# Expert-weight prefetch: a third lent chunk, with the SBUF layout repacked around it (softmax statistics, expert output buffer, arena size)

A Trainium2 kernel in raw Bass, reviewed for correctness before it was run.

## The reference

~~~python
import math
import jax, jax.numpy as jnp
from jax import lax
import numpy as np
D_MODEL = 1024
BATCH = 1
SEQ = 256
DEPTH = 1
GRID_W = 64
MEM_LEN = 256
MEM_HEADS = 4
MEM_HEAD_DIM = 128
HEAD_DIM = 64
NA_HEADS = 8
NA_WIN_ROWS = 8
NA_WIN_COLS = 16
DIL_GROUPS = ((128, 1), (512, 4), (2048, 16))
DIL_HEADS_PER_GROUP = 4
DIL_HEADS = DIL_HEADS_PER_GROUP * len(DIL_GROUPS)
DIL_BLOCK = 128
T5_BUCKETS = 32
T5_MAX_DIST = 1024
N_EXPERTS = 32
TOP_K = 4
D_FF = D_MODEL
SWIGLU_ALPHA = 1.702
SWIGLU_LIMIT = 7.0
MOE_BLOCK = 128
RMS_EPS = 1e-6
NEG_INF = -1e30
N_BRANCH = 3
WIDTH_A = NA_HEADS * HEAD_DIM
WIDTH_B = DIL_HEADS * HEAD_DIM
WIDTH_B_OUT = DIL_HEADS_PER_GROUP * HEAD_DIM
WIDTH_C = MEM_HEADS * MEM_HEAD_DIM
IN_COLS = 3 * WIDTH_A + 3 * WIDTH_B + WIDTH_C + N_BRANCH * D_MODEL
kernel_name = "hybrid_gated_na_dilated_mem_moe_encoder"
def rms_norm(x, g):
    xf = x.astype(jnp.float32)
    y = xf * lax.rsqrt(jnp.mean(xf * xf, axis=-1, keepdims=True) + RMS_EPS)
    return (y * g.astype(jnp.float32)).astype(x.dtype)
def neighbourhood_attention(q, k, v, rpb):
    B, S, H, dh = q.shape
    rows = S // GRID_W
    wr = min(NA_WIN_ROWS, rows)
    wc = NA_WIN_COLS
    qg = q.reshape(B, rows, GRID_W, H, dh)
    kg = k.reshape(B, rows, GRID_W, H, dh)
    vg = v.reshape(B, rows, GRID_W, H, dh)
    col = jnp.arange(GRID_W)
    col_start = jnp.clip(col - wc // 2, 0, GRID_W - wc)
    col_idx = col_start[:, None] + jnp.arange(wc)[None, :]
    dc = col_idx - col[:, None]
    scale = dh ** -0.5
    def one_row(r):
        rs = jnp.clip(r - wr // 2, 0, rows - wr)
        k_rows = lax.dynamic_slice_in_dim(kg, rs, wr, axis=1)
        v_rows = lax.dynamic_slice_in_dim(vg, rs, wr, axis=1)
        k_win = k_rows[:, :, col_idx]
        v_win = v_rows[:, :, col_idx]
        q_r = lax.dynamic_index_in_dim(qg, r, axis=1, keepdims=False)
        s = jnp.einsum('bqhd,bnqchd->bhqnc', q_r, k_win).astype(jnp.float32) * scale
        dr = rs + jnp.arange(wr) - r
        bias = rpb[:, dr[None, :, None] + NA_WIN_ROWS - 1, dc[:, None, :] + NA_WIN_COLS - 1]
        s = s + bias[None].astype(jnp.float32)
        p = jax.nn.softmax(s.reshape(B, H, GRID_W, wr * wc), axis=-1)
        p = p.reshape(B, H, GRID_W, wr, wc).astype(v.dtype)
        return jnp.einsum('bhqnc,bnqchd->bqhd', p, v_win)
    out = lax.map(one_row, jnp.arange(rows))
    return out.transpose(1, 0, 2, 3, 4).reshape(B, S, H * dh)
def t5_bucket(rel):
    half = T5_BUCKETS // 2
    max_exact = half // 2
    ret = jnp.where(rel > 0, half, 0)
    n = jnp.abs(rel)
    nf = jnp.maximum(n, 1).astype(jnp.float32)
    large = max_exact + (jnp.log(nf / max_exact) / math.log(T5_MAX_DIST / max_exact)
                         * (half - max_exact)).astype(jnp.int32)
    large = jnp.minimum(large, half - 1)
    return ret + jnp.where(n < max_exact, n, large)
def dilated_group_attention(q, k, v, t5_bias, window, dil):
    B, S, H, dh = q.shape
    half = (window // 2) // dil
    L = S // dil
    def split(t):
        return t.reshape(B, L, dil, H, dh).transpose(0, 2, 1, 3, 4)
    qs, ks, vs = split(q), split(k), split(v)
    nb = -(-L // DIL_BLOCK)
    Lp = nb * DIL_BLOCK
    nk = DIL_BLOCK + 2 * half
    qs = jnp.pad(qs, ((0, 0), (0, 0), (0, Lp - L), (0, 0), (0, 0)))
    kp = jnp.pad(ks, ((0, 0), (0, 0), (half, Lp - L + half), (0, 0), (0, 0)))
    vp = jnp.pad(vs, ((0, 0), (0, 0), (half, Lp - L + half), (0, 0), (0, 0)))
    key_idx = jnp.arange(nb)[:, None] * DIL_BLOCK + jnp.arange(nk)[None, :]
    kb = kp[:, :, key_idx]
    vb = vp[:, :, key_idx]
    qb = qs.reshape(B, dil, nb, DIL_BLOCK, H, dh)
    s = jnp.einsum('brnqhd,brnkhd->brnhqk', qb, kb).astype(jnp.float32) * (dh ** -0.5)
    qi = jnp.arange(nb)[:, None] * DIL_BLOCK + jnp.arange(DIL_BLOCK)[None, :]
    ki = key_idx - half
    rel = ki[:, None, :] - qi[:, :, None]
    valid = (jnp.abs(rel) <= half) & (ki[:, None, :] >= 0) & (ki[:, None, :] < L)
    bias = t5_bias[t5_bucket(rel * dil)].astype(jnp.float32)
    s = s + bias.transpose(0, 3, 1, 2)[None, None]
    s = jnp.where(valid[None, None, :, None], s, NEG_INF)
    lse = jax.nn.logsumexp(s, axis=-1)
    p = jnp.exp(s - lse[..., None]).astype(v.dtype)
    o = jnp.einsum('brnhqk,brnkhd->brnqhd', p, vb)
    o = o.reshape(B, dil, Lp, H, dh)[:, :, :L].transpose(0, 2, 1, 3, 4).reshape(B, S, H, dh)
    lse = lse.transpose(0, 1, 2, 4, 3).reshape(B, dil, Lp, H)[:, :, :L]
    lse = lse.transpose(0, 2, 1, 3).reshape(B, S, H)
    return o, lse
def dilated_mixture(q, k, v, t5_bias):
    B, S, _, dh = q.shape
    G = DIL_HEADS_PER_GROUP
    outs, lses = [], []
    for gi, (window, dil) in enumerate(DIL_GROUPS):
        sl = slice(gi * G, (gi + 1) * G)
        o, l = dilated_group_attention(q[:, :, sl], k[:, :, sl], v[:, :, sl],
                                       t5_bias[:, sl], window, dil)
        outs.append(o)
        lses.append(l)
    w = jax.nn.softmax(jnp.stack(lses, axis=0), axis=0).astype(q.dtype)
    o = jnp.sum(w[..., None] * jnp.stack(outs, axis=0), axis=0)
    return o.reshape(B, S, G * dh)
def memory_attention(q, mk, mv):
    B, S, H, dh = q.shape
    s = jnp.einsum('bshd,bmhd->bhsm', q, mk).astype(jnp.float32) * (dh ** -0.5)
    p = jax.nn.softmax(s, axis=-1).astype(mv.dtype)
    return jnp.einsum('bhsm,bmhd->bshd', p, mv).reshape(B, S, H * dh)
def moe_ffn(h, router_w, router_b, w_gu, b_gu, w_dn, b_dn):
    N, D = h.shape
    logits = (h @ router_w).astype(jnp.float32) + router_b.astype(jnp.float32)
    top_val, top_idx = lax.top_k(logits, TOP_K)
    top_w = jax.nn.softmax(top_val, axis=-1)
    A = N * TOP_K
    e_flat = top_idx.reshape(-1)
    tok_flat = jnp.repeat(jnp.arange(N, dtype=jnp.int32), TOP_K)
    w_flat = top_w.reshape(-1)
    order = jnp.argsort(e_flat)
    e_sorted = e_flat[order]
    counts = jnp.bincount(e_flat, length=N_EXPERTS)
    starts = jnp.cumsum(counts) - counts
    padded = (counts + MOE_BLOCK - 1) // MOE_BLOCK * MOE_BLOCK
    pad_ends = jnp.cumsum(padded)
    pad_starts = pad_ends - padded
    dest = pad_starts[e_sorted] + (jnp.arange(A) - starts[e_sorted])
    n_slots = (-(-A // MOE_BLOCK)) * MOE_BLOCK + N_EXPERTS * MOE_BLOCK
    n_blocks = n_slots // MOE_BLOCK
    slot_tok = jnp.zeros((n_slots,), jnp.int32).at[dest].set(tok_flat[order])
    slot_w = jnp.zeros((n_slots,), h.dtype).at[dest].set(w_flat[order].astype(h.dtype))
    block_expert = jnp.minimum(
        jnp.searchsorted(pad_ends, jnp.arange(n_blocks) * MOE_BLOCK, side='right'), N_EXPERTS - 1)
    xs = h[slot_tok].reshape(n_blocks, MOE_BLOCK, D)
    def expert_block(args):
        xb, e = args
        gu = xb @ w_gu[e] + b_gu[e]
        g = jnp.minimum(gu[:, :D_FF], SWIGLU_LIMIT)
        u = jnp.clip(gu[:, D_FF:], -SWIGLU_LIMIT, SWIGLU_LIMIT)
        a = (u + 1.0) * (g * jax.nn.sigmoid(SWIGLU_ALPHA * g))
        return a @ w_dn[e] + b_dn[e]
    ys = lax.map(expert_block, (xs, block_expert)).reshape(n_slots, D)
    return jnp.zeros_like(h).at[slot_tok].add(ys * slot_w[:, None])
def setup_inputs(seed: int = 0) -> dict:
    key = jax.random.key(seed)
    ks = jax.random.split(key, 24)
    f32 = jnp.float32
    nrm = lambda k, shape, s: jax.random.normal(k, shape, f32) * s
    L = DEPTH
    return {
        "x": nrm(ks[0], (BATCH, SEQ, D_MODEL), 1.0),
        "mem": nrm(ks[1], (BATCH, MEM_LEN, D_MODEL), 1.0),
        "attn_norm_g": 1.0 + nrm(ks[2], (L, D_MODEL), 0.02),
        "mem_norm_g": 1.0 + nrm(ks[3], (L, D_MODEL), 0.02),
        "w_in": nrm(ks[4], (L, D_MODEL, IN_COLS), D_MODEL ** -0.5),
        "w_mem_kv": nrm(ks[5], (L, D_MODEL, 2 * WIDTH_C), D_MODEL ** -0.5),
        "na_rpb": nrm(ks[6], (L, NA_HEADS, 2 * NA_WIN_ROWS - 1, 2 * NA_WIN_COLS - 1), 0.2),
        "t5_rel_bias": nrm(ks[7], (T5_BUCKETS, DIL_HEADS), 0.2),
        "w_branch_a": nrm(ks[8], (L, WIDTH_A, D_MODEL), WIDTH_A ** -0.5),
        "w_branch_b": nrm(ks[9], (L, WIDTH_B_OUT, D_MODEL), WIDTH_B_OUT ** -0.5),
        "w_branch_c": nrm(ks[10], (L, WIDTH_C, D_MODEL), WIDTH_C ** -0.5),
        "w_out": nrm(ks[11], (L, D_MODEL, D_MODEL), D_MODEL ** -0.5),
        "ffn_norm_g": 1.0 + nrm(ks[12], (L, D_MODEL), 0.02),
        "router_w": nrm(ks[13], (L, D_MODEL, N_EXPERTS), D_MODEL ** -0.5),
        "router_b": nrm(ks[14], (L, N_EXPERTS), 0.01),
        "expert_w_gate_up": nrm(ks[15], (L, N_EXPERTS, D_MODEL, 2 * D_FF), D_MODEL ** -0.5),
        "expert_b_gate_up": nrm(ks[16], (L, N_EXPERTS, 2 * D_FF), 0.02),
        "expert_w_down": nrm(ks[17], (L, N_EXPERTS, D_FF, D_MODEL), D_FF ** -0.5),
        "expert_b_down": nrm(ks[18], (L, N_EXPERTS, D_MODEL), 0.02),
        "final_norm_g": 1.0 + nrm(ks[19], (D_MODEL,), 0.02),
    }
def reference(x, mem, attn_norm_g, mem_norm_g, w_in, w_mem_kv, na_rpb, t5_rel_bias,
              w_branch_a, w_branch_b, w_branch_c, w_out, ffn_norm_g, router_w, router_b,
              expert_w_gate_up, expert_b_gate_up, expert_w_down, expert_b_down, final_norm_g):
    B, S, D = x.shape
    M = mem.shape[1]
    split_points = list(np.cumsum([WIDTH_A, WIDTH_A, WIDTH_A, WIDTH_B, WIDTH_B, WIDTH_B, WIDTH_C])[:])
    for l in range(DEPTH):
        h = rms_norm(x, attn_norm_g[l])
        proj = h @ w_in[l]
        qa, ka, va, qb, kb, vb, qc, gate_logits = jnp.split(proj, split_points, axis=-1)
        qa = qa.reshape(B, S, NA_HEADS, HEAD_DIM)
        ka = ka.reshape(B, S, NA_HEADS, HEAD_DIM)
        va = va.reshape(B, S, NA_HEADS, HEAD_DIM)
        qb = qb.reshape(B, S, DIL_HEADS, HEAD_DIM)
        kb = kb.reshape(B, S, DIL_HEADS, HEAD_DIM)
        vb = vb.reshape(B, S, DIL_HEADS, HEAD_DIM)
        qc = qc.reshape(B, S, MEM_HEADS, MEM_HEAD_DIM)
        gates = jax.nn.sigmoid(gate_logits.astype(jnp.float32)).astype(x.dtype)
        gates = gates.reshape(B, S, N_BRANCH, D)
        m = rms_norm(mem, mem_norm_g[l])
        mk, mv = jnp.split(m @ w_mem_kv[l], 2, axis=-1)
        mk = mk.reshape(B, M, MEM_HEADS, MEM_HEAD_DIM)
        mv = mv.reshape(B, M, MEM_HEADS, MEM_HEAD_DIM)
        y_a = neighbourhood_attention(qa, ka, va, na_rpb[l]) @ w_branch_a[l]
        y_b = dilated_mixture(qb, kb, vb, t5_rel_bias) @ w_branch_b[l]
        y_c = memory_attention(qc, mk, mv) @ w_branch_c[l]
        merged = gates[:, :, 0] * y_a + gates[:, :, 1] * y_b + gates[:, :, 2] * y_c
        x = x + merged @ w_out[l]
        h = rms_norm(x, ffn_norm_g[l])
        y = moe_ffn(h.reshape(B * S, D), router_w[l], router_b[l], expert_w_gate_up[l],
                    expert_b_gate_up[l], expert_w_down[l], expert_b_down[l])
        x = x + y.reshape(B, S, D)
    return rms_norm(x, final_norm_g)
_drawn_inputs = setup_inputs
def setup_inputs(seed=0):
    import zlib
    import numpy as np
    out = dict(_drawn_inputs(seed))
    spreads = {}
    factors = {'mem_norm_g': 5.021,
     'expert_b_gate_up': 5.124,
     'expert_b_down': 5.932,
     'final_norm_g': 8.055,
     'na_rpb': 2.867,
     't5_rel_bias': 6.426,
     'router_b': 3.416}
    for name, (base, spread) in spreads.items():
        noise = np.random.default_rng([zlib.crc32(name.encode()), seed]).standard_normal(out[name].shape)
        drawn = base * np.exp(spread * noise) if base else spread * noise
        out[name] = __import__('jax').numpy.asarray(drawn.astype(out[name].dtype))
    for name, factor in factors.items():
        out[name] = (out[name] * factor).astype(out[name].dtype)
    return out
~~~

## The kernel before

This version passed the check below.

Parts that the change does not touch are left out, as marked.

~~~python
import math
from contextlib import ExitStack
import numpy as np
import concourse.bass as bass
from concourse import mybir
F32 = mybir.dt.float32
F32R = mybir.dt.float32r
I32 = mybir.dt.int32
ALU = mybir.AluOpType
ACT = mybir.ActivationFunctionType
AX_X = mybir.AxisListType.X
P = 128
D = 1024
KC = D // P
S = 256
T = S // P
MEM = 256
GRID_W, WIN_COLS, WIN_ROWS = 64, 16, 8
NA_HEADS, HD = 8, 64
DIL = (1, 4, 16)
DIL_WINDOW = (128, 512, 2048)
GROUP_HEADS = 4
DIL_HEADS = GROUP_HEADS * len(DIL)
MEM_HEADS, MEM_HD = 4, 128
T5_BUCKETS, T5_MAX_DIST = 32, 1024
EXPERTS, TOP_K = 32, 4
ALPHA, LIMIT, EPS = 1.702, 7.0, 1e-6
NEG = -1e30
SENTINEL = -3e38
REPLACED = -3.2e38
NO_SLOT = 4096.0
BLK = 64
CHUNK = 2048
RING = 20
FRONT_RING = 6
SPLIT_SLOT = 6
SCORE_SLOT = 8
SECOND_SPLIT_SLOT = 10
FRONT_SLOT = 12
FRONT_WORK = 22784
LATE_PARTS = (39, 41)
IMAGES = 3
EXPERT_CHUNKS = 12
MAX_OVERFLOW = S * TOP_K // BLK
REL = 2 * S
IMG = 2 * P + 2
SLOTS_W = 256
FRONT = ([("mem", i) for i in range(4)] + [("in", i) for i in (15, 16)] + [("in", i) for i in range(15)]
         + [("in", i) for i in range(17, 21)]
         + [("branch_a", 0), ("in", 25), ("in", 26), ("branch_a", 1), ("in", 27), ("branch_c", 0), ("in", 28),
            ("branch_c", 1), ("in", 21), ("branch_b", 0), ("in", 22), ("in", 23), ("in", 24)]
         + [("out", i) for i in range(4)])
NF = len(FRONT)
OUT0 = NF - 4
LAST_A, ONLY_B = FRONT.index(("branch_a", 1)), FRONT.index(("branch_b", 0))
WIDE = (("mem", 2), ("in", 4), ("in", 12), ("in", 17), ("in", 19), ("in", 25))
WIDE_FIRST = [i for i, chunk in enumerate(FRONT) if chunk in WIDE]
WIDE_LAST = [i + 1 for i in WIDE_FIRST]
assert all(FRONT[i + 1] == (FRONT[i][0], FRONT[i][1] + 1) for i in WIDE_FIRST)
PLAIN = [sum(not kind.startswith("branch") for kind, _ in FRONT[:i]) for i in range(NF + 1)]
MERGE_BANK = (6, 7, 2, 3)
UNITS = [("C", 0, 0), ("C", 1, 0)] + [("A", j, 0) for j in range(4)] + [("B", j, g) for j in range(2) for g in range(3)]
NU = len(UNITS)
OUTPUT_OF = [0, 1, 2, 3, 4, 5, 6, 6, 6, 7, 7, 7]
LAST_OF_B = (8, 11)
SCALE_AT = {2: 0, 3: 1, 4: 2, 5: 3, 6: 4, 7: 5, 8: 6, 11: 7}
TURN_LAG, PV_LAG = 3, 4
WARM = 18
STEP_AFTER = {6: 0, 7: 1, 10: 2, 11: 3, 12: 4, 13: 5, 18: 6, 19: 7, 20: 8, 22: 9, 23: 10, 24: 11, 27: 12, 28: 13, 29: 14,
              30: 15}
T5_STORE_AFTER = 11
STEP_SLOT = {s: i for i, s in STEP_AFTER.items()}
DOWN_BIAS_AT = {9: (0, 0), 10: (0, 1), 11: (1, 0), 12: (1, 1)}
IMAGE_AFTER = {u: 9 if u < 2 + IMAGES else STEP_SLOT[u - IMAGES] + FRONT_RING for u in range(2, NU)}
EARLY_AFTER = {36: 0, 38: 4, 39: 6, 40: 8, 41: 10}
FIRST_LAP = {2: 38, 12: 38, 14: 40, 18: 41, 16: NF}
FIRST_LONG = 4
LENT_TO = 5
LENT = (EXPERT_CHUNKS * LENT_TO + 2, EXPERT_CHUNKS * LENT_TO + 3)
QK_DONE, QKV_DONE = {"C": 6, "A": 10, "B": 18}, {"C": 6, "A": 12, "B": 21}
QKT = {0: 0, 1: 2, 2: 4, 3: 6, 6: 8, 7: 10, 8: 12, 9: 14, 10: 16, 11: 18, 15: 20, 16: 22}
V_COL = {4: 0, 5: 256, 12: 512, 13: 768, 14: 1024}
Q_SCALE = {0: HD ** -0.5, 1: HD ** -0.5, 6: HD ** -0.5, 7: HD ** -0.5, 8: HD ** -0.5,
           15: MEM_HD ** -0.5, 16: MEM_HD ** -0.5}
GATE_BRANCH = {**{i: (1, i - 17) for i in range(17, 21)}, **{i: (0, i - 25) for i in range(25, 29)},
               **{i: (1, i - 21) for i in range(21, 25)}}
def own_parity(u):
    kind, _, g = UNITS[u]
    return kind == "B" and g > 0
def image_rows(u):
    kind, j, g = UNITS[u]
# ... lines 92 to 98 left out
PART_PAIRS = ((0, 0), (1, 0), (0, 1))
def output_blocks(o):
    kind, j, _ = UNITS[last_unit_of(o)]
    return {"C": (20 + 2 * j, 2), "A": (j, 1), "B": (16 + j, 1)}[kind]
def gate_up_chunk(n):
    return EXPERT_CHUNKS * n - 4 if n else 0
def down_chunk(n):
    return gate_up_chunk(n + 1) + KC if n + 1 < EXPERTS else EXPERT_CHUNKS * EXPERTS - 4
def transfers():
    short, long, down = [(j, 2) for j in range(0, KC, 2)], [(0, 4), (4, 4)], [(KC, 2), (KC + 2, 2)]
    end_down = [(KC, 2), (KC + 2, 1), (KC + 3, 1)]
    order = [(0, *t) for t in short]
    for n in range(1, EXPERTS):
        lent = [(0, 4), (4, 2), (6, 1), (7, 1)]
        order += [(n, *t) for t in (lent if n == LENT_TO else long if FIRST_LONG <= n < EXPERTS - 1 else short)]
        order += [(n - 1, *t) for t in (down if n < EXPERTS - 1 else end_down)]
    order += [(EXPERTS - 1, *t) for t in end_down]
    c, out = 0, {}
    for e, j, m in order:
        out[c] = (e, j, m)
        c += m
    return out
TRANSFERS = transfers()
def last_unit_of(o):
    return max(u for u in range(NU) if OUTPUT_OF[u] == o)
def build(nc, t):
    w_in = t["w_in"].rearrange("l (k p) c -> (l p) k c", p=P)
    w_mem = t["w_mem_kv"].rearrange("l (k p) c -> (l p) k c", p=P)
    w_out = t["w_out"].rearrange("l (k p) c -> (l p) k c", p=P)
    w_br = {b: t[f"w_{b}"].rearrange("l (k p) c -> (l p) k c", p=P) for b in ("branch_a", "branch_b", "branch_c")}
    w_gu = t["expert_w_gate_up"].rearrange("l e (p a) c -> (l e) p (a c)", p=P)
    w_dn = t["expert_w_down"].rearrange("l e (k p a) c -> (l e) p k (a c)", p=P, a=4)
    b_gu = t["expert_b_gate_up"]
    na_rows = t["na_rows"]
    t5_scratch = nc.dram_tensor("t5_scratch", [DIL_HEADS, REL], F32, kind="Internal").ap()
    with ExitStack() as ctx:
        def sb(name, shape, dt=F32):
            return ctx.enter_context(nc.sbuf_tensor(name, shape, dt))
        def sem(name):
            return ctx.enter_context(nc.semaphore(name))
        ident = sb("ident", [P, P])
        g_rows = sb("g_rows", [4 * KC, P])
        g_cols = sb("g_cols", [P, 4 * KC])
        eps = sb("eps", [P, 1])
        x = sb("x_tokens", [P, T, D])
        xn = sb("x_normed", [P, T, D])
        hHL = sb("h_T_parts", [P, 2, KC, S], F32R)
        h_at = nc.sbuf_base - 2 * KC * S * 4
        until_ranked = sb("until_ranked", [P, 512])
        rw = until_ranked[:, 0:KC * EXPERTS].rearrange("p (k e) -> p k e", k=KC)
        earlier, ones = until_ranked[:, 256:256 + P], until_ranked[:, 256 + P:512]
        rb = sb("router_b_sb", [P, EXPERTS])
        stack4 = sb("stack4", [P, EXPERTS])
        pick_raw = sb("pick_raw", [P, 2, EXPERTS + 1])
        sumsq = sb("sumsq", [P, 4, T])
        rstd = sb("rstd", [P, 4, T])
        row_max = sb("row_max", [P, NU, 4])
        neg_max = sb("neg_max", [P, 8, 4])
        exp_sum = sb("exp_sum", [P, NU, 4])
        inv_sum = sb("inv_sum", [P, 8, 4])
        ovf = sb("ovf", [P, MAX_OVERFLOW + 1], I32)
        b_tmp = sb("b_tmp", [P, 2, 4])
        base = -(-nc.sbuf_base // 64) * 64
        FRONT0, MOE0 = FRONT_SLOT * CHUNK, RING * CHUNK
        arena = nc.alloc_sbuf_tensor_at("arena", [P, FRONT0 + FRONT_WORK], F32, offset=base)
        ring = arena[:, 0:RING * CHUNK].rearrange("p (r c) -> p r c", r=RING)
        def split_at(name, at, *dims):
            return nc.alloc_sbuf_tensor_at(name, [P, *dims], F32R, offset=base + 4 * at)
        def area(off, *dims):
            n = int(np.prod(dims))
            assert off + n <= FRONT0 + FRONT_WORK
            flat = arena[:, off:off + n]
            if len(dims) == 2:
                return flat.rearrange("p (a b) -> p a b", a=dims[0])
            if len(dims) == 3:
                return flat.rearrange("p (a b c) -> p a b c", a=dims[0], b=dims[1])
            if len(dims) == 4:
                return flat.rearrange("p (a b c d) -> p a b c d", a=dims[0], b=dims[1], c=dims[2])
            return flat
        pT = area(FRONT0, 2, 2, 2, S)
        image = area(FRONT0 + 2048, IMAGES, 2, IMG)
        na_mask = area(FRONT0 + 2048 + IMAGES * 2 * IMG, 4, GRID_W // 2)
        v = area(FRONT0 + 4352, T, 1280)
        mv = area(FRONT0 + 6912, T, MEM_HEADS * MEM_HD)
        qkT = area(FRONT0 + 8192, 24, S)
        mkT = area(FRONT0 + 14336, MEM_HEADS, MEM)
        gates = area(FRONT0 + 16384, T, D)
        onehot = area(FRONT0 + 4352, REL)[0:T5_BUCKETS + 3, :]
        t5_in = area(FRONT0 + 4864, DIL_HEADS)[0:T5_BUCKETS + 3, :]
        mem_raw = area(FRONT0, T, D)
        mem_n = area(FRONT0 + 16384, T, D)
        t5_rows = area(FRONT0 + 16384, REL)[0:DIL_HEADS, :]
        scores = ring[:, SCORE_SLOT:SCORE_SLOT + 2, :].rearrange("p a (b h t k) -> p (a b) h t k", b=2, h=2, t=2)
        w_parts = [split_at("w_parts", SPLIT_SLOT * CHUNK, 2, CHUNK), split_at("w_parts_odd", SECOND_SPLIT_SLOT * CHUNK, 2, CHUNK)]
        qkP = split_at("attention_parts", FRONT0 + 8192, 24, S)
        mkP = split_at("memory_parts", FRONT0 + 14336, MEM_HEADS, MEM)
        mergedHL = split_at("merged_T_parts", FRONT0 + 18688, 2, KC, S)
        mHL = split_at("mem_T_parts", FRONT0 + 8192, 2, KC, MEM)
        late_parts = nc.alloc_sbuf_tensor_at("late_parts", [P, 2, CHUNK], F32R, offset=h_at)
        def parts_at(i):
            return late_parts[:] if i in LATE_PARTS else w_parts[i % 2][:]
# ... lines 200 to 204 left out
        XT = nc.alloc_sbuf_tensor_at("gathered_T", [P, 2, KC, 2 * BLK], F32, offset=h_at)
        bias_raw = nc.alloc_sbuf_tensor_at("bias_raw", [P, 2, 512], F32, offset=h_at + 4 * 2 * KC * 2 * BLK)
        bias_parts = nc.alloc_sbuf_tensor_at("bias_parts", [P, 2, 512], F32R, offset=h_at + 4 * (2 * KC * 2 * BLK + 2 * 512))
        place = [MOE0]
        def moe(*dims):
            at = place[0]
            place[0] += int(np.prod(dims))
            return area(at, *dims)
        x1T = area(MOE0, KC, S)
        sq_tmp = xn[:, :, 0:SLOTS_W]
        P_pair, PW = moe(T, 2 * BLK), moe(T, 2 * BLK)
        WT = moe(2, S)
        ends_le = area(place[0], MAX_OVERFLOW, EXPERTS)
        gate_c, up_c = moe(512), moe(512)
        iota, part_sums = moe(BLK), moe(T, 4)
        assert place[0] <= FRONT0 + 18688
        router_parts = area(place[0], S)
        sig = moe(512)
        y_sb, aT = moe(512), moe(4, P)
        wT_sel = moe(S)[0:EXPERTS, :]
        pick = split_at("pick", place[0], 2, 2 * BLK)
        moe(2 * 2 * BLK)
        until_routed = area(place[0], 512)
        logits, top8, replaced = moe(T, 40), moe(T, 8), moe(T, 40)
        mask, neg_top = moe(T, EXPERTS), moe(T)
        prob, prob_m, w_sum, w_inv = moe(T, EXPERTS), moe(T, EXPERTS), moe(T), moe(T)
        tmp_a, tmp_b, count = moe(T, EXPERTS), moe(T, EXPERTS), moe(EXPERTS)
        w_sel, keys = moe(T, EXPERTS), moe(T, EXPERTS + 4)
        okeys = moe(T, EXPERTS)
        extra, ends = moe(EXPERTS), moe(EXPERTS)
        ovf_f = moe(MAX_OVERFLOW)
        final_g, far_iota, b_dn = x[:, 0, :], x[:, 1, :], x[0:EXPERTS, 1, :]
        final = xn[:]
        ps = ctx.enter_context(nc.psum_tensor("ps", [P, 8, 512], F32))
        landed = [sem(f"landed{i}") for i in range(RING)]
        lent_in = {c: sem(f"lent_in{c}") for c in LENT}
        sums_open = sem("sums_open")
        first_in, t5_in_done, consts_in = sem("first_in"), sem("t5_in_done"), sem("consts_in")
        mem_in = [sem(f"mem_in{i}") for i in range(T)]
        x_in = sem("x_in")
        t5_saved = sem("t5_saved")
        image_in = [sem(f"image_in{i}") for i in range(IMAGES)]
        iota_in, b_dn_in, final_g_in = sem("iota_in"), sem("b_dn_in"), sem("final_g_in")
        branch_evac = sem("branch_evac")
# ... lines 249 to 276 left out
        gate_ready, gu_drained, sig_ready = sem("gate_ready"), sem("gu_drained"), sem("sig_ready")
        prod_ready, act_ready = sem("prod_ready"), sem("act_ready")
        aT_ps, aT_ready, y_ready = sem("aT_ps"), sem("aT_ready"), sem("y_ready")
        sums_done = sem("sums_done")
        final_ready, half_squares, half_mean = sem("final_ready"), sem("half_squares"), sem("half_mean")
        dve_chain = sem("dve_chain")
        eps_ready = sem("eps_ready")
        block = ctx.enter_context(nc.Block())
        def front_landed(eng, i):
            eng.wait_ge(landed[i % FRONT_RING], 16 * (i // FRONT_RING + 1))
        def ring_slot(c):
            return (c + SCORE_SLOT) % RING
        def front_fills(r):
            return len(range(r, NF, FRONT_RING)) if r < FRONT_RING else 0
        x_flat = x[:].rearrange("p t c -> p (t c)")
        bias_flat = bias_raw[:].rearrange("p b c -> p (b c)")
        lent_pieces = {LENT[0]: [bias_flat[:, 0:512], bias_flat[:, 512:1024], until_ranked[:], until_routed],
                       LENT[1]: [x_flat[:, 512 * i:512 * (i + 1)] for i in range(4)]}
        def piece(c, i):
            return lent_pieces[c][i] if c in LENT else ring[:, ring_slot(c), 512 * i:512 * (i + 1)]
        def fills_through(c):
            return front_fills(ring_slot(c)) + sum(ring_slot(b) == ring_slot(c) for b in TRANSFERS if b <= c and b not in LENT)
        ALL_CHUNKS = EXPERTS * EXPERT_CHUNKS
        def overflow_fills(j):
            return front_fills(ring_slot(j)) + sum(ring_slot(c) == ring_slot(j) for c in TRANSFERS if c not in LENT) + 1
        def by_row(dst, tt):
            return dst[:, tt, :].rearrange("p (a q) -> p a q", a=KC)
        def rows_of(src, tt):
            return src[:, tt, :].rearrange("p (q a) -> p a q", a=KC)
        def bcast(ap, axis, n):
            dims = [list(d) for d in ap.ap]
            return bass.AP(ap.tensor, ap.offset, dims[:axis] + [[0, n]] + dims[axis:])
        def reversed_tiles(ap):
            dims = [list(d) for d in ap.ap]
            step, n = dims[-1]
            return bass.AP(ap.tensor, ap.offset + (P - 1) * step, dims[:-1] + [[P * step, n // P], [-step, P]])
        def output_parts(o):
            b, n = output_blocks(o)
# ... lines 315 to 321 left out
        def _(sp):
            def load_weights(e, j, m, r):
                if j < KC:
                    src = w_gu[bass.ds(e, 1), :, j * CHUNK:(j + m) * CHUNK].rearrange("o p c -> (o p) c")
                else:
                    first = (j - KC) % 2 * CHUNK
                    src = w_dn[bass.ds(e, 1), :, (j - KC) // 2, first:first + m * CHUNK].rearrange("o p c -> (o p) c")
                sp.dma_start(ring[:, r:r + m, :].rearrange("p r c -> p (r c)"), src).then_inc(landed[r], 16)
            for tt in range(T):
# ... lines 331 to 333 left out
            for i in range(NF):
# ... lines 335 to 359 left out
                if i in EARLY_AFTER:
                    if i == 36:
                        sp.wait_ge(pv_done, NU)
                    if i == 38:
                        sp.wait_ge(branch_evac, 4)
                    if i == 40:
                        sp.wait_ge(chunk_used, ONLY_B + 1)
                    c = EARLY_AFTER[i]
                    load_weights(*TRANSFERS[c], ring_slot(c))
                if i == FRONT_RING - 1:
                    sp.dma_start(na_mask[:], t["na_mask"]).then_inc(consts_in, 16)
# ... lines 371 to 373 left out
                    sp.dma_start(rw, t["router_w"].rearrange("l (k p) e -> (l p) k e", p=P)).then_inc(consts_in, 16)
                    sp.dma_start(rb[:], bass.AP(t["router_b"].tensor, 0, [[0, P], [1, EXPERTS]])).then_inc(consts_in, 16)
                if i == T5_STORE_AFTER:
                    sp.wait_ge(t5_copied, 1)
                    sp.dma_start(t5_scratch, t5_rows).then_inc(t5_saved, 16)
                    sp.wait_ge(t5_saved, 16)
                for u in range(2, NU):
                    if i != IMAGE_AFTER[u]:
                        continue
                    if u - 2 >= IMAGES:
                        sp.wait_ge(scores_drained, u - IMAGES + 1)
                    row = image_rows(u)
                    rows, row = (na_rows, row) if row < NA_HEADS else (t5_scratch, row - NA_HEADS)
                    sp.dma_start(image[:, (u - 2) % IMAGES], bass.AP(rows.tensor, row * REL, [[2, P], [REL, 2], [1, IMG]])
                                 ).then_inc(image_in[(u - 2) % IMAGES], 16)
            def load_bias():
                for part in range(2):
                    for h in range(2):
                        row = EXPERTS * (2 * part + h)
                        sp.dma_start(bias_raw[row:row + EXPERTS], b_gu[0].rearrange("e (b h c) -> h e b c", b=2, h=2)[h]
                                     ).then_inc(bias_in, 16)
            sp.wait_ge(merged_ready, 4)
            sp.dma_start(iota, bass.AP(t["iota"].tensor, 0, [[0, P], [1, BLK]])).then_inc(iota_in, 16)
            for c, used in FIRST_LAP.items():
                sp.wait_ge(chunk_used, used)
                if used == NF:
                    load_bias()
                load_weights(*TRANSFERS[c], ring_slot(c))
            def lend(c, first, n, place):
                e, j, _ = TRANSFERS[c]
                src = w_gu[bass.ds(e, 1), :, j * CHUNK + 512 * first:j * CHUNK + 512 * (first + n)].rearrange("o p c -> (o p) c")
                sp.dma_start(place, src).then_inc(lent_in[c], 16)
            sp.wait_ge(normed, 3)
            sp.wait_ge(tile_normed, 1)
            sp.wait_ge(sums_open, 1)
            lend(LENT[1], 0, 4, x_flat)
            lend(LENT[0], 2, 1, until_ranked[:])
            sp.wait_ge(bias_ready, 1)
            lend(LENT[0], 0, 2, bias_flat)
            for c, (_, _, m) in TRANSFERS.items():
                if c < RING or c in LENT:
                    continue
                sp.wait_ge(chunk_used, NF + c - RING + m)
                load_weights(*TRANSFERS[c], ring_slot(c))
                if c == RING:
                    sp.wait_ge(routed, 1)
                    lend(LENT[0], 3, 1, until_routed)
                if c == gate_up_chunk(LENT_TO + 2):
                    assert c - RING + m > LENT[1]
                    sp.dma_start(b_dn, t["expert_b_down"].rearrange("l e c -> (l e) c")).then_inc(b_dn_in, 16)
                    sp.dma_start(final_g, bass.AP(t["final_norm_g"].tensor, 0, [[0, P], [1, D]])).then_inc(final_g_in, 16)
            sp.wait_ge(routed, 1)
            n_over = sp.value_load(ovf[0:1, MAX_OVERFLOW:MAX_OVERFLOW + 1], min_val=0, max_val=MAX_OVERFLOW)
            with sp.If(0 < n_over):
                sp.dma_start(far_iota, bass.AP(t["iota"].tensor, 0, [[0, P], [1, D]])).then_inc(iota_in, 16)
                with sp.Fori(0, MAX_OVERFLOW) as b:
                    with sp.If(b < n_over):
                        e_b = sp.value_load(ovf[0:1, bass.ds(b, 1)], min_val=0, max_val=EXPERTS - 1)
                        sp.wait_ge(chunk_used, b * EXPERT_CHUNKS + (NF + ALL_CHUNKS))
                        for j in range(0, EXPERT_CHUNKS, 2):
                            load_weights(e_b, j, 2, ring_slot(j))
            for tt in range(T):
# ... lines 436 to 439 left out
        def _(pool):
            for i in range(NF):
                if i:
                    front_landed(pool, i)
                for h in range(2):
                    half = slice(h * CHUNK // 2, (h + 1) * CHUNK // 2)
                    pool.wait_ge(high_ready, 2 * i + h + 1)
                    last = nc.gpsimd.tensor_tensor(parts_at(i)[:, 1, half], ring[:, i % FRONT_RING, half],
# ... lines 448 to 452 left out
        def _(pe):
# ... lines 454 to 612 left out
            for i, (kind, n) in enumerate(FRONT):
# ... lines 614 to 622 left out
                if kind.startswith("branch"):
                    pe.wait_ge(scores_drained, NU)
                    if i - PLAIN[i]:
                        pe.wait_ge(branch_evac, i - PLAIN[i])
# ... lines 627 to 692 left out
            open_with_x(1, 0).then_inc(sums_open, 1)
            def gather_half(half, width, bank=3):
                for k in range(4):
                    for tt in range(T):
# ... lines 697 to 699 left out
            def scatter(wt_slot, by_bank=None):
                for tt in range(T):
                    for hn in range(2):
                        if by_bank and tt + hn:
                            last.then_inc(by_bank, 1)
                        last = mm(ps[:, 4 + 2 * tt + hn, :], WT[64 * hn:64 * hn + 64, wt_slot, tt * P:(tt + 1) * P],
                                  y_sb[64 * hn:64 * hn + 64, :], False, False, skip_group_check=True)
                if by_bank:
                    last.then_inc(by_bank, 1)
            def bias_rows(pick_slot, first=True):
                for b in range(2):
                    mm(ps[:, b, :], pick[:, pick_slot, :], bias_parts[:, b, :], first, False, skip_group_check=True)
            def gate_up(weights, k, xt, first=False):
                for b in range(2):
                    for h in range(2):
                        last = mm(ps[64 * h:64 * h + 64, b, :], xt[:, k, :],
                                  weights(2 * b + h), first, k == KC - 1,
                                  skip_group_check=True)
                last.then_inc(chunk_used, 1)
# ... lines 719 to 722 left out
            def turn_act():
                for f in range(4):
                    last = nc.tensor.transpose(ps[:, 2, f * P:(f + 1) * P], sig.rearrange("p (q f) -> p f q", f=4)[:, f, :], ident[:])
                last.then_inc(aT_ps, 1)
            def down(slot, j, bank):
                for kk in range(2):
                    k = 2 * (j - KC) + kk
                    for hn in range(2):
                        last = mm(ps[64 * hn:64 * hn + 64, bank, :], aT[:, k % 4, BLK * (k // 4):BLK * (k // 4) + BLK],
                                  ring[:, slot, kk * D + 512 * hn:kk * D + 512 * (hn + 1)],
                                  k == 0, k == KC - 1)
# ... lines 734 to 737 left out
                                    ).then_inc(wT_ps if tt else WT_ps, 1)
            def add_down_bias(tt, hn):
                pe.wait_ge(b_dn_in, 16)
                mm(ps[:, 4 + 2 * tt + hn, :], wT_sel[:, tt * P:(tt + 1) * P], b_dn[:, 512 * hn:512 * (hn + 1)],
                   False, False, skip_group_check=True)
            pe.wait_ge(P_ready, 1)
            pe.wait_ge(normed, 3)
            pe.wait_ge(tile_normed, 1)
            gather_half(0, 2 * BLK)
            gather_half(1, 2 * BLK, 2)
            def weights_landed(c):
                if c in LENT:
                    pe.wait_ge(lent_in[c], {LENT[0]: 48, LENT[1]: 16}[c])
                else:
                    pe.wait_ge(landed[ring_slot(c)], 16 * fills_through(c))
            def down_products(n, bank):
                pe.wait_ge(aT_ready, n + 1)
                for j in range(KC, EXPERT_CHUNKS):
                    c = down_chunk(n) + j - KC
                    if c in TRANSFERS:
                        weights_landed(c)
                    down(ring_slot(c), j, bank)
            for n in range(EXPERTS):
                xt = XT[:, n // 2 % 2, :, BLK * (n % 2):BLK * (n % 2) + BLK]
                if n:
# ... lines 763 to 770 left out
                for k in range(KC):
                    c = gate_up_chunk(n) + k
                    if c in TRANSFERS:
                        weights_landed(c)
                    if n == 0 and k == 4:
                        pe.wait_ge(XT_ready, 2)
                    gate_up(lambda i: piece(c, i), k, xt, n == 0 and k == 0)
                    if k == 3:
# ... lines 779 to 785 left out
                        if n >= 2:
                            pe.wait_ge(y_ready, n - 1)
                            scatter((n - 2) % 2)
                        if n in DOWN_BIAS_AT:
                            add_down_bias(*DOWN_BIAS_AT[n])
                        if n >= 1:
                            pe.wait_ge(PW_ready, n)
# ... lines 793 to 850 left out
        def _(act):
            def square_sums(src, junk, m, arrive=None):
# ... lines 853 to 858 left out
                nc.scalar.activation(rstd[:, m, :], sumsq[:, m, :], ACT.Sqrt, scale=1.0 / D, bias=eps[:, 0:1]
                                     ).then_inc(std_ready, 1)
            def high_of_turned(parts, turn_no, gain, banks, first=0):
                for q, bank in enumerate(banks, first):
                    act.wait_ge(turned, 4 * turn_no + q + 1)
# ... lines 864 to 916 left out
            for i, (kind, n) in enumerate(FRONT):
# ... lines 918 to 962 left out
                if i in STEP_AFTER:
                    s = STEP_AFTER[i]
                    u = s - TURN_LAG
                    if 0 <= u < NU:
# ... lines 967 to 970 left out
                        nc.scalar.copy(pT[:, u % 2, 1, 0:k], ps[:, 7, 0:k * S].rearrange("p (k q) -> p k q", k=k)).then_inc(pT_act, 1)
                    if s < NU and s == last_unit_of(OUTPUT_OF[s]):
                        for w in range(NU):
                            if OUTPUT_OF[w] == OUTPUT_OF[s] and w not in LAST_OF_B:
                                exps(w)
                    u = s - PV_LAG
                    if 0 <= u < NU and u == last_unit_of(OUTPUT_OF[u]):
                        o = OUTPUT_OF[u]
                        act.wait_ge(pv_done, u + 1)
# ... lines 980 to 1004 left out
            nc.scalar.copy(bias_parts[:], bias_raw[:]).then_inc(bias_high, 1)
            def move_gathered(half, xt, width, count_before, bank=3):
                act.wait_ge(gathered, count_before + 1)
                for k in range(4):
                    c = 4 * half + k
                    last = nc.scalar.mul(xt[:, c, 0:width], ps[:, bank, k * P:k * P + width],
                                         g_cols[:, 3 * KC + c:3 * KC + c + 1])
                last.then_inc(XT_ready, 1)
            for half in range(2):
                move_gathered(half, XT[:, 0], 2 * BLK, half, 3 - half)
            def move_weights(n, wt_slot):
                act.wait_ge(WT_ps, n + 2)
                nc.scalar.copy(WT[:, wt_slot, :], ps[:, 3, 0:S]).then_inc(WT_ready, 1)
            def sigmoid(n):
                act.wait_ge(gate_ready, n + 1)
                nc.scalar.activation(sig, gate_c, ACT.Sigmoid, scale=ALPHA).then_inc(sig_ready, 1)
            def move_down(chunks, bank):
                act.wait_ge(chunk_used, chunks + NF)
                nc.scalar.copy(y_sb, ps[:, bank, :]).then_inc(y_ready, 1)
            for n in range(EXPERTS):
                if n:
                    move_weights(n - 1, (n - 1) % 2)
                if n + 2 < EXPERTS:
                    move_gathered(n % 2, XT[:, (n // 2 + 1) % 2], 2 * BLK, n + 2)
                sigmoid(n)
                if n:
                    move_down(down_chunk(n - 1) + 4, 3)
            move_weights(EXPERTS - 1, (EXPERTS - 1) % 2)
            n_over = act.value_load(ovf[0:1, MAX_OVERFLOW:MAX_OVERFLOW + 1], min_val=0, max_val=MAX_OVERFLOW)
            with act.If(0 < n_over):
                with act.Fori(0, MAX_OVERFLOW) as b:
                    with act.If(b < n_over):
                        for half in range(2):
                            move_gathered(half, XT[:, 0], BLK, b * 2 + (EXPERTS + half))
                        move_weights(b + EXPERTS, 1)
                        sigmoid(b + EXPERTS)
                        move_down(b * EXPERT_CHUNKS + (ALL_CHUNKS + EXPERT_CHUNKS), 3)
            nc.scalar.activation(b_tmp[:, 0, 0:1], eps[:], ACT.Sqrt)
            for tt in range(T):
                for h in range(2):
                    cols = slice(512 * h, 512 * h + 512)
                    act.wait_ge(sums_done, 2 * tt + h + 1)
                    last = nc.scalar.activation(final[:, tt, cols], ps[:, 4 + 2 * tt + h, :], ACT.Square,
                                                accum_out=part_sums[:, tt, h:h + 1])
                    last.then_inc(half_squares, 1)
                act.wait_ge(half_squares, 2 * tt + 2)
                act.wait_ge(half_mean, tt + 1)
                nc.scalar.activation(rstd[:, 3, tt:tt + 1], part_sums[:, tt, 1:2], ACT.Sqrt, scale=1.0 / D,
                                     bias=sumsq[:, 3, tt:tt + 1]).then_inc(std_ready, 1)
        @block.vector
        def _(dve):
# ... lines 1056 to 1061 left out
            def normalise(src, dst, m):
# ... lines 1063 to 1066 left out
                last.then_inc(normed, 1)
            def low_of_turned(parts, turn_no, gain, banks, first=0):
                for q, bank in enumerate(banks, first):
                    dve.wait_ge(h_high, 4 * turn_no + q + 1)
                    high = parts[:, 0, 2 * q:2 * q + 2, :].bitcast(F32)
                    src = ps[:, bank, :].rearrange("p (k t) -> p k t", k=2)
                    if gain is None:
                        last = vec.tensor_tensor(parts[:, 1, 2 * q:2 * q + 2, :], src, high, ALU.subtract)
# ... lines 1075 to 1104 left out
            for i, (kind, n) in enumerate(FRONT):
# ... lines 1106 to 1134 left out
                if i in STEP_AFTER:
                    s = STEP_AFTER[i]
                    if s < NU:
# ... lines 1138 to 1170 left out
                        if s == last_unit_of(o):
                            top = row_max[:, s, :]
                            if kind_u == "B":
                                top = b_tmp[:, 0, :]
                                link(vec.tensor_reduce(top, row_max[:, s - 2:s + 1, :].rearrange("p u c -> p c u"), AX_X, ALU.max))
                            vec.tensor_scalar(neg_max[:, o, :], top, -1.0, None, ALU.mult).then_inc(max_ready, 1)
                    u = s - TURN_LAG
                    if 0 <= u < NU:
# ... lines 1179 to 1183 left out
                    if s in SCALE_AT:
# ... lines 1185 to 1188 left out
                        if UNITS[w][0] == "B":
                            total = b_tmp[:, 1, :]
                            link(vec.tensor_reduce(total, exp_sum[:, w - 2:w + 1, :].rearrange("p u c -> p c u"), AX_X, ALU.add))
                        vec.reciprocal(inv_sum[:, o, :], total).then_inc(inverse_ready, 1)
                    u = s - PV_LAG
                    if 0 <= u < NU and u == last_unit_of(OUTPUT_OF[u]):
# ... lines 1195 to 1259 left out
            def pick_rows(pick_slot, e):
                vec.tensor_copy(pick[:, pick_slot, :].rearrange("p (h s) -> p h s", h=2),
                                bcast(pick_raw[:, :, e].rearrange("p h o -> p (h o)"), 2, BLK)).then_inc(pick_ready, 1)
            def expert(n, key_tile, slots, e, chunks, pick_next=None):
                dve.wait_ge(WT_ps, n + 1)
                for tt in range(T):
# ... lines 1266 to 1268 left out
                if pick_next is not None:
                    pick_rows(pick_next, slice(n + 1, n + 2))
                dve.wait_ge(chunk_used, chunks)
                vec.tensor_scalar(gate_c, ps[:, 0, :], LIMIT, None, ALU.min).then_inc(gate_ready, 1)
                vec.tensor_scalar(up_c, ps[:, 1, :], -LIMIT, LIMIT, ALU.max, ALU.min).then_inc(gu_drained, 1)
                dve.wait_ge(gate_ready, n + 1)
                dve.wait_ge(gu_drained, n + 2)
                vec.scalar_tensor_tensor(up_c, up_c, 1.0, gate_c, ALU.add, ALU.mult).then_inc(prod_ready, 1)
                dve.wait_ge(prod_ready, n + 1)
                dve.wait_ge(sig_ready, n + 1)
                vec.tensor_tensor(sig, up_c, sig, ALU.mult).then_inc(act_ready, 1)
                dve.wait_ge(aT_ps, n + 1)
                vec.tensor_copy(aT, ps[:, 2, :].rearrange("p (f s) -> p f s", f=4)).then_inc(aT_ready, 1)
            for n in range(EXPERTS):
                if n % 2 == 0 and n + 2 < EXPERTS:
# ... lines 1284 to 1288 left out
                expert(n, keys, iota[:, 0:BLK], slice(n, n + 1), NF + gate_up_chunk(n) + KC,
                       (n + 1) % 2 if n + 1 < EXPERTS else None)
            dve.wait_ge(chunk_used, ALL_CHUNKS + NF)
            vec.tensor_copy(y_sb, ps[:, 0, :]).then_inc(y_ready, 1)
            dve.wait_ge(routed, 1)
            n_over = dve.value_load(ovf[0:1, MAX_OVERFLOW:MAX_OVERFLOW + 1], min_val=0, max_val=MAX_OVERFLOW)
# ... lines 1295 to 1327 left out
def constants():
# ... lines 1329 to 1346 left out
    return {"pick": pick.reshape(P, 2, EXPERTS + 1), "bucket_onehot": onehot, "group_of_head": group, "na_mask": na_mask, "ident": np.eye(P, dtype=np.float32),
            "stack4": np.tile(np.eye(EXPERTS, dtype=np.float32), (4, 1)),
            "earlier": np.triu(np.ones((P, P), np.float32), 1), "iota": np.arange(D, dtype=np.float32)}
_DIRECT = ["x", "mem", "w_in", "w_mem_kv", "t5_rel_bias", "w_branch_a", "w_branch_b", "w_branch_c", "w_out", "router_w",
           "router_b", "expert_w_gate_up", "expert_b_gate_up", "expert_w_down", "expert_b_down", "final_norm_g"]
def kernel(**inputs):
# ... lines 1353 to 1366 left out
    t = {n: nc.dram_tensor(f"in_{n}", a.shape, mybir.dt.from_np(a.dtype), kind="ExternalInput").ap()
         for n, a in arrays.items()}
    t["out"] = nc.dram_tensor("out_0", (1, S, D), F32, kind="ExternalOutput").ap()
# ... lines 1370 to 1373 left out
~~~

## The change

The change lets the expert weight stream run further ahead by lending three chunks of one expert's gate/up weights to SBUF outside the ring, where before there were two. To make room, it moves the attention statistics into an unused gap of the front arena and lets the down-projection output `y_sb` share the buffer of `gate_c`. The arena grows so that a full chunk (`behind_work`) fits behind the MoE work area. The lent expert moves from 5 to 6, and the down-bias products move one expert later.

~~~diff
--- before.py
+++ after.py
@@ -36,9 +36,9 @@
 SPLIT_SLOT = 6
 SCORE_SLOT = 8
 SECOND_SPLIT_SLOT = 10
 FRONT_SLOT = 12
-FRONT_WORK = 22784
+FRONT_WORK = 23024
 LATE_PARTS = (39, 41)
 IMAGES = 3
 EXPERT_CHUNKS = 12
 MAX_OVERFLOW = S * TOP_K // BLK
@@ -69,15 +69,15 @@
 STEP_AFTER = {6: 0, 7: 1, 10: 2, 11: 3, 12: 4, 13: 5, 18: 6, 19: 7, 20: 8, 22: 9, 23: 10, 24: 11, 27: 12, 28: 13, 29: 14,
               30: 15}
 T5_STORE_AFTER = 11
 STEP_SLOT = {s: i for i, s in STEP_AFTER.items()}
-DOWN_BIAS_AT = {9: (0, 0), 10: (0, 1), 11: (1, 0), 12: (1, 1)}
+DOWN_BIAS_AT = {10: (0, 0), 11: (0, 1), 12: (1, 0), 13: (1, 1)}
 IMAGE_AFTER = {u: 9 if u < 2 + IMAGES else STEP_SLOT[u - IMAGES] + FRONT_RING for u in range(2, NU)}
 EARLY_AFTER = {36: 0, 38: 4, 39: 6, 40: 8, 41: 10}
 FIRST_LAP = {2: 38, 12: 38, 14: 40, 18: 41, 16: NF}
 FIRST_LONG = 4
-LENT_TO = 5
-LENT = (EXPERT_CHUNKS * LENT_TO + 2, EXPERT_CHUNKS * LENT_TO + 3)
+LENT_TO = 6
+LENT = tuple(EXPERT_CHUNKS * LENT_TO + j for j in (1, 2, 3))
 QK_DONE, QKV_DONE = {"C": 6, "A": 10, "B": 18}, {"C": 6, "A": 12, "B": 21}
 QKT = {0: 0, 1: 2, 2: 4, 3: 6, 6: 8, 7: 10, 8: 12, 9: 14, 10: 16, 11: 18, 15: 20, 16: 22}
 V_COL = {4: 0, 5: 256, 12: 512, 13: 768, 14: 1024}
 Q_SCALE = {0: HD ** -0.5, 1: HD ** -0.5, 6: HD ** -0.5, 7: HD ** -0.5, 8: HD ** -0.5,
@@ -108,9 +108,9 @@
     short, long, down = [(j, 2) for j in range(0, KC, 2)], [(0, 4), (4, 4)], [(KC, 2), (KC + 2, 2)]
     end_down = [(KC, 2), (KC + 2, 1), (KC + 3, 1)]
     order = [(0, *t) for t in short]
     for n in range(1, EXPERTS):
-        lent = [(0, 4), (4, 2), (6, 1), (7, 1)]
+        lent = [(0, 4), (4, 1), (5, 1), (6, 1), (7, 1)]
         order += [(n, *t) for t in (lent if n == LENT_TO else long if FIRST_LONG <= n < EXPERTS - 1 else short)]
         order += [(n - 1, *t) for t in (down if n < EXPERTS - 1 else end_down)]
     order += [(EXPERTS - 1, *t) for t in end_down]
     c, out = 0, {}
@@ -151,12 +151,8 @@
         stack4 = sb("stack4", [P, EXPERTS])
         pick_raw = sb("pick_raw", [P, 2, EXPERTS + 1])
         sumsq = sb("sumsq", [P, 4, T])
         rstd = sb("rstd", [P, 4, T])
-        row_max = sb("row_max", [P, NU, 4])
-        neg_max = sb("neg_max", [P, 8, 4])
-        exp_sum = sb("exp_sum", [P, NU, 4])
-        inv_sum = sb("inv_sum", [P, 8, 4])
         ovf = sb("ovf", [P, MAX_OVERFLOW + 1], I32)
         b_tmp = sb("b_tmp", [P, 2, 4])
         base = -(-nc.sbuf_base // 64) * 64
         FRONT0, MOE0 = FRONT_SLOT * CHUNK, RING * CHUNK
@@ -177,8 +173,11 @@
             return flat
         pT = area(FRONT0, 2, 2, 2, S)
         image = area(FRONT0 + 2048, IMAGES, 2, IMG)
         na_mask = area(FRONT0 + 2048 + IMAGES * 2 * IMG, 4, GRID_W // 2)
+        stats_at = FRONT0 + 4096
+        row_max, exp_sum = area(stats_at, NU, 4), area(stats_at + 64, NU, 4)
+        neg_max, inv_sum = area(stats_at + 128, 8, 4), area(stats_at + 192, 8, 4)
         v = area(FRONT0 + 4352, T, 1280)
         mv = area(FRONT0 + 6912, T, MEM_HEADS * MEM_HD)
         qkT = area(FRONT0 + 8192, 24, S)
         mkT = area(FRONT0 + 14336, MEM_HEADS, MEM)
@@ -219,9 +218,9 @@
         iota, part_sums = moe(BLK), moe(T, 4)
         assert place[0] <= FRONT0 + 18688
         router_parts = area(place[0], S)
         sig = moe(512)
-        y_sb, aT = moe(512), moe(4, P)
+        y_sb, aT = gate_c, moe(4, P)
         wT_sel = moe(S)[0:EXPERTS, :]
         pick = split_at("pick", place[0], 2, 2 * BLK)
         moe(2 * 2 * BLK)
         until_routed = area(place[0], 512)
@@ -232,8 +231,10 @@
         w_sel, keys = moe(T, EXPERTS), moe(T, EXPERTS + 4)
         okeys = moe(T, EXPERTS)
         extra, ends = moe(EXPERTS), moe(EXPERTS)
         ovf_f = moe(MAX_OVERFLOW)
+        behind_work = area(FRONT0 + FRONT_WORK - CHUNK, CHUNK)
+        assert place[0] <= FRONT0 + FRONT_WORK - CHUNK
         final_g, far_iota, b_dn = x[:, 0, :], x[:, 1, :], x[0:EXPERTS, 1, :]
         final = xn[:]
         ps = ctx.enter_context(nc.psum_tensor("ps", [P, 8, 512], F32))
         landed = [sem(f"landed{i}") for i in range(RING)]
@@ -289,9 +290,10 @@
         def front_fills(r):
             return len(range(r, NF, FRONT_RING)) if r < FRONT_RING else 0
         x_flat = x[:].rearrange("p t c -> p (t c)")
         bias_flat = bias_raw[:].rearrange("p b c -> p (b c)")
-        lent_pieces = {LENT[0]: [bias_flat[:, 0:512], bias_flat[:, 512:1024], until_ranked[:], until_routed],
+        lent_pieces = {LENT[2]: [behind_work[:, 512 * i:512 * (i + 1)] for i in range(4)],
+                       LENT[0]: [bias_flat[:, 0:512], bias_flat[:, 512:1024], until_ranked[:], until_routed],
                        LENT[1]: [x_flat[:, 512 * i:512 * (i + 1)] for i in range(4)]}
         def piece(c, i):
             return lent_pieces[c][i] if c in LENT else ring[:, ring_slot(c), 512 * i:512 * (i + 1)]
         def fills_through(c):
@@ -393,17 +395,18 @@
                         sp.dma_start(bias_raw[row:row + EXPERTS], b_gu[0].rearrange("e (b h c) -> h e b c", b=2, h=2)[h]
                                      ).then_inc(bias_in, 16)
             sp.wait_ge(merged_ready, 4)
             sp.dma_start(iota, bass.AP(t["iota"].tensor, 0, [[0, P], [1, BLK]])).then_inc(iota_in, 16)
+            def lend(c, first, n, place):
+                e, j, _ = TRANSFERS[c]
+                src = w_gu[bass.ds(e, 1), :, j * CHUNK + 512 * first:j * CHUNK + 512 * (first + n)].rearrange("o p c -> (o p) c")
+                sp.dma_start(place, src).then_inc(lent_in[c], 16)
             for c, used in FIRST_LAP.items():
                 sp.wait_ge(chunk_used, used)
                 if used == NF:
                     load_bias()
                 load_weights(*TRANSFERS[c], ring_slot(c))
-            def lend(c, first, n, place):
-                e, j, _ = TRANSFERS[c]
-                src = w_gu[bass.ds(e, 1), :, j * CHUNK + 512 * first:j * CHUNK + 512 * (first + n)].rearrange("o p c -> (o p) c")
-                sp.dma_start(place, src).then_inc(lent_in[c], 16)
+            lend(LENT[2], 0, 4, behind_work)
             sp.wait_ge(normed, 3)
             sp.wait_ge(tile_normed, 1)
             sp.wait_ge(sums_open, 1)
             lend(LENT[1], 0, 4, x_flat)
@@ -746,9 +749,9 @@
             gather_half(0, 2 * BLK)
             gather_half(1, 2 * BLK, 2)
             def weights_landed(c):
                 if c in LENT:
-                    pe.wait_ge(lent_in[c], {LENT[0]: 48, LENT[1]: 16}[c])
+                    pe.wait_ge(lent_in[c], {LENT[0]: 48, LENT[1]: 16, LENT[2]: 16}[c])
                 else:
                     pe.wait_ge(landed[ring_slot(c)], 16 * fills_through(c))
             def down_products(n, bank):
                 pe.wait_ge(aT_ready, n + 1)
@@ -1017,19 +1020,20 @@
                 nc.scalar.copy(WT[:, wt_slot, :], ps[:, 3, 0:S]).then_inc(WT_ready, 1)
             def sigmoid(n):
                 act.wait_ge(gate_ready, n + 1)
                 nc.scalar.activation(sig, gate_c, ACT.Sigmoid, scale=ALPHA).then_inc(sig_ready, 1)
-            def move_down(chunks, bank):
+            def move_down(chunks, bank, n):
                 act.wait_ge(chunk_used, chunks + NF)
+                act.wait_ge(prod_ready, n + 1)
                 nc.scalar.copy(y_sb, ps[:, bank, :]).then_inc(y_ready, 1)
             for n in range(EXPERTS):
                 if n:
                     move_weights(n - 1, (n - 1) % 2)
                 if n + 2 < EXPERTS:
                     move_gathered(n % 2, XT[:, (n // 2 + 1) % 2], 2 * BLK, n + 2)
                 sigmoid(n)
                 if n:
-                    move_down(down_chunk(n - 1) + 4, 3)
+                    move_down(down_chunk(n - 1) + 4, 3, n)
             move_weights(EXPERTS - 1, (EXPERTS - 1) % 2)
             n_over = act.value_load(ovf[0:1, MAX_OVERFLOW:MAX_OVERFLOW + 1], min_val=0, max_val=MAX_OVERFLOW)
             with act.If(0 < n_over):
                 with act.Fori(0, MAX_OVERFLOW) as b:
@@ -1037,9 +1041,9 @@
                         for half in range(2):
                             move_gathered(half, XT[:, 0], BLK, b * 2 + (EXPERTS + half))
                         move_weights(b + EXPERTS, 1)
                         sigmoid(b + EXPERTS)
-                        move_down(b * EXPERT_CHUNKS + (ALL_CHUNKS + EXPERT_CHUNKS), 3)
+                        move_down(b * EXPERT_CHUNKS + (ALL_CHUNKS + EXPERT_CHUNKS), 3, b + EXPERTS)
             nc.scalar.activation(b_tmp[:, 0, 0:1], eps[:], ACT.Sqrt)
             for tt in range(T):
                 for h in range(2):
                     cols = slice(512 * h, 512 * h + 512)
~~~

## The check

The check is the build for the chip, then a run in the instruction-level simulator with its race detector on. The run must end, and the outputs must be finite and agree with the reference within bounds. The ways it can end:

A. it passes
B. a data race: two accesses to the same memory (SBUF, PSUM or DRAM) that nothing orders, a PSUM bank conflict among them
C. a semaphore race: a wait that different increments can meet, or an increment or clear that is not ordered with a wait and can change what the wait sees
D. deadlock or hang: instructions wait on each other for ever, whether the build finds the cycle, the simulator stops, or the run times out
E. NaN or inf turns up in an output or on the way
F. wrong values: finite, but they differ from the reference by more than the check allows
G. a read of memory that was never written or still holds another tile's data, or an access out of bounds
H. the build refuses the kernel: no space, an operand or instruction that the hardware rules do not allow, or a check of the builder such as low-precision accumulation
I. the chip stops the program with an error

## The review, before the run

**`y_sb = gate_c` (least trusted).**
- For expert n, DVE writes `gate_c`, ACT reads it in `sigmoid(n)`, and DVE reads it in the product. ACT then overwrites it with the output of expert n-1.
- The DVE read is covered by the new `act.wait_ge(prod_ready, n + 1)`.
- The ACT read has no semaphore of its own, because `prod_ready` does not depend on `sig_ready`. It rests on ScalarE's strict FIFO: an earlier read followed by a later write on one engine. That is safe in an in-order stream, though a detector that wanted a semaphore here would complain.
- PE reads `y_sb` of expert n-1 in trip n+1, at `k == 3`, after `y_ready >= n`. DVE's next `gate_c` write waits for `chunk_used` through k = 7 of that trip, which PE issues after the scatter. The old code already relied on PE order in this way.
- After the last trip, DVE writes `y_sb` after waiting for `prod_ready` and `sig_ready` 32. The earlier scatter was already needed before that write.
- In the overflow path, `b + EXPERTS` gives the same count that `sigmoid` uses.

**Deadlock.** `move_down(n-1)` now needs the product of expert n. That product needs gate/up of n, `WT_ps` n+1 and DVE's own semaphores. In trip n, PE's scatter needs `y_ready` n-1, which needs the product of n-1 and not that of n. No cycle arises.

**Statistics at `FRONT0 + 4096`.**
- `na_mask` ends at 2048 + 1548 + 128 = 3724 and `v` starts at 4352. The four arrays occupy 4096–4144, 4160–4208, 4224–4256 and 4288–4320, so nothing shown overlaps them.
- The region lies in ring slot 14, which early chunk 6 overwrites at i = 39. SP has passed `pv_done >= NU` at i = 36.
- `SCALE_AT` precedes each unit's turn, and the output is stored transposed, so `inv_sum` must be applied before the turn. Every statistics read therefore precedes PV, and `pv_done` covers them all.

**`behind_work`.**
- The MoE allocations end at 20854 relative to `FRONT0`. The chunk occupies 20976–23024, so the assertion holds with 122 words spare.
- It overlaps `mergedHL` (18688–22784). `lend(LENT[2], ...)` follows the last `FIRST_LAP` entry, which waits `chunk_used >= NF`, so the out-projection has finished reading.
- Nothing writes the region afterwards. PE waits `lent_in` ≥ 16, from one DMA.

**Lent chunk indices.** `gate_up_chunk(6)` = 68. The transfers are 68 (four chunks), then 72, 73, 74 and 75 singly. `LENT` = 73, 74, 75 matches j = 5, 6, 7.
- `LENT[0]` gets three DMAs against a wait of 48. `LENT[1]` and `LENT[2]` get one each.
- Slots 1–3 receive no load there, and `fills_through` skips them. Chunk 72 fills slot 0 alone after chunk 52 is used. Chunk 92 refills slots 0–3 after `NF + 76`.

**Reuse of `x`.** `b_dn` and `final_g` load at c = 92, where 92 - 20 + 4 = 76 > 74, so lent chunk 74 has been consumed. PE waits `b_dn_in` before its first bias product at expert 10.

**MoE buffers shifted by 512 words.** `aT`, `wT_sel`, `pick` and the routing scratch lay within the `mergedHL` span before and still do. `until_routed` covers the same scratch arrays as before.

**Space.** The arena grows by 960 bytes and the removed tensors free 640, a net 320 bytes. Total use is about 222 KiB against 224 KiB of active SBUF per partition (the Trainium skill, "SBUF"). The previous version was already above the 208 KiB left by a descriptor carve-out, so that reservation cannot apply here. The exact allocator limit is not shown, which leaves a small risk.

**Uninitialised reads and numerics.** The statistics are written before they are read, as before, and the operands and arithmetic are unchanged.

Chances: A 84%, B 7%, C 1%, D 2%, E 1%, F 1%, G 1%, H 3%, I 0%.

Forecast: A.

## The result

The version failed with a data race.

~~~text
RaceCondition: Single-core race (core 0)
WRITE(arena_49) without proper synchronization with prior op READ(arena_49) which is Activation instruction #295, but this WRITE is only synchronized with Activation instructions through #294.
Prior Instruction I-6291 : ACT Activation wait:S[gate_ready]>=2 out=[dt.float32@arena_49_set+43080:[[47600, 128], [1, 512]]] in=[dt.float32@arena_49_set+41984:[[47600, 128], [1, 512]], 0, 1.702, 0] func=ActivationFunctionType.Sigmoid  update:S[sig_ready]++1
Current Instruction I-6294 : ACT TensorCopy wait:S[prod_ready]>=2 out=[dt.float32@arena_49_set+41984:[[47600, 128], [1, 512]]] in=[dt.float32@ps_set+1536:[[4096, 128], [1, 512]]]  update:S[y_ready]++1
~~~

## The repair

A later version passed the same check. Against the failing version:

~~~diff
--- before.py
+++ after.py
@@ -1018,18 +1018,19 @@
             def move_weights(n, wt_slot):
                 act.wait_ge(WT_ps, n + 2)
                 nc.scalar.copy(WT[:, wt_slot, :], ps[:, 3, 0:S]).then_inc(WT_ready, 1)
             def sigmoid(n):
                 act.wait_ge(gate_ready, n + 1)
                 nc.scalar.activation(sig, gate_c, ACT.Sigmoid, scale=ALPHA).then_inc(sig_ready, 1)
             def move_down(chunks, bank, n):
                 act.wait_ge(chunk_used, chunks + NF)
                 act.wait_ge(prod_ready, n + 1)
+                act.wait_ge(sig_ready, n + 1)
                 nc.scalar.copy(y_sb, ps[:, bank, :]).then_inc(y_ready, 1)
             for n in range(EXPERTS):
                 if n:
                     move_weights(n - 1, (n - 1) % 2)
                 if n + 2 < EXPERTS:
                     move_gathered(n % 2, XT[:, (n // 2 + 1) % 2], 2 * BLK, n + 2)
                 sigmoid(n)
                 if n:
                     move_down(down_chunk(n - 1) + 4, 3, n)
~~~

## Why

**The fault.** It comes from one line of the change, `y_sb, aT = gate_c, moe(4, P)`, together with a wait that guards only one of the buffer's two readers. Before the change `y_sb` had 512 words of its own. After it, the ACT copy in `move_down` overwrites the buffer that `sigmoid` on the same engine has just read.

**Matching the message to the code.**
- `MOE0` is 20 × 2048 = 40960. `P_pair` and `PW` take 256 words each and `WT` takes 512, so `gate_c` starts at 41984. That is the address the prior instruction reads and the current one writes.
- `up_c` (512), `iota` (64) and `part_sums` (8) follow `gate_c`, so `sig` starts at 43080, the prior instruction's output.
- The prior instruction waits for `gate_ready>=2`. `sigmoid(n)` waits for n + 1, so n = 1.
- The current instruction waits for `prod_ready>=2` and reads `ps_set+1536`, which is bank 3. It is the copy in `move_down(..., 3, 1)`.
- Both belong to trip 1 of ACT's expert loop. Trip 0 calls no `move_down`, so this is the first place the pair can occur.

**Order of events.**
1. DVE writes `gate_c` for expert 1 and raises `gate_ready` to 2.
2. That releases two readers: ACT's `sigmoid(1)` and DVE's `vec.scalar_tensor_tensor(up_c, up_c, 1.0, gate_c, ...)`.
3. DVE's product raises `prod_ready` to 2. It waits for `gate_ready` and `gu_drained`. `dve.wait_ge(sig_ready, n + 1)` stands only after the product, so `prod_ready` 2 shows `sigmoid(0)` finished but says nothing of `sigmoid(1)`.
4. ACT's copy waits for `chunk_used` and `prod_ready`. By the message, neither chain proves that Activation instruction #295, the sigmoid, has finished: the write is synchronized only "through #294".

The detector does not accept ACT's program order as proof that the read is complete.

**The repair.** It adds one line, `act.wait_ge(sig_ready, n + 1)`, before the copy.
- `sigmoid` raises `sig_ready` on completion, and no other line shown raises it. In the main loop the value n + 1 needs sigmoids 0 to n, so the read must be complete before the write.
- The overflow path passes `b + EXPERTS` to both functions, so the count holds there too.
- It adds no cycle, because ACT has issued that sigmoid before it reaches the wait.
- The `prod_ready` wait is still needed, because it guards DVE's read of the same buffer. Each wait covers one reader.

The line supplies a real completion order and does not hide the access. The version with it passed the same check.

**What has nothing to do with it.** The third lent chunk, `behind_work`, the moved statistics, the larger `FRONT_WORK`, `LENT_TO` and `DOWN_BIAS_AT` all stand unchanged in the passing version. Giving `y_sb` its own buffer again would remove this pair as well. That is not run, and it would need 512 words where the scratch allocations end only 122 words below `behind_work`.

**Not settled.** The message does not say which semaphore chain reaches #294, and much of PE's expert loop is left out. Whether later trips would have raised the same report is not shown, since the run stopped at the first.

## On a chip

Nothing shown settles it. The Trainium skill, "VectorE: DVE Perf Modes", measures stale same-engine read-after-write without a semaphore, a ScalarE case included, but this is a write after a read. "ScalarE: Activation LUTs" says back-to-back ACTIVATEs overlap by about 93 ns, yet no page says whether a later write can overtake an earlier instruction's reads on that engine.

## The review in hindsight

The review found the cause and chose another letter. It named `y_sb = gate_c` as the least trusted place, and it saw that "The ACT read has no semaphore of its own, because `prod_ready` does not depend on `sig_ready`." More exactly, the read does raise `sig_ready`, but `move_down` did not wait for it.

The step that went wrong came next: "It rests on ScalarE's strict FIFO", "That is safe in an in-order stream, though a detector that wanted a semaphore here would complain." It took in-order issue as proof that the read had finished. It then left open how the detector would judge the pair, although the check runs with that detector on, and gave B 7%.

The code showed the convention before any run. ACT waits for its own increment with `act.wait_ge(half_squares, 2 * tt + 2)` before it uses its own sums. DVE waits for its own `gate_ready`, `gu_drained` and `prod_ready` inside `expert`. Those are reads after writes, but they show that in these places, on ACT and DVE, the kernel does not take program order as completion.

The review's own account held a contrast too. For the last `y_sb` copy on DVE it counted both `prod_ready` and `sig_ready` 32, one wait per reader of `gate_c`. In `move_down` it counted only one.

The remaining checks (lent chunk indices, statistics placement, `behind_work`, space) agree with the repaired version passing unchanged in those parts.

## What to carry to other kernels

When two buffers are merged into one, list every reader of the old contents and find, for each, a wait before the new write on a semaphore count that needs that read's completion, or an explicit drain. Include readers on the engine that does the new write: in this check, program order on ACT did not count as completion of the read. A wait on one reader's semaphore does not by itself cover a sibling reader released by the same event.
